# A change to a kernel

A Trainium2 kernel in Tile for eight cores. Each change is traced through the code before it is run; then its result is given, and at the end why.

## The inputs

From the reference program:

~~~python
D_MODEL = 2048
BATCH = 1
SEQ = 256
DEPTH = 1
CHUNK = 64
N_META = 16
D_MIX = D_MODEL
ATTN_WIDTH = D_MIX // 2
N_DIFF_HEADS = 8
DIFF_HEAD_DIM = ATTN_WIDTH // (2 * N_DIFF_HEADS)
V_HEAD_DIM = 2 * DIFF_HEAD_DIM
ROT_DIM = DIFF_HEAD_DIM // 4
ROPE_THETA = 500000.0
Q_BLOCK = 128
SSD_WIDTH = D_MIX - ATTN_WIDTH
SSD_HEAD_DIM = 64
N_SSD_HEADS = SSD_WIDTH // SSD_HEAD_DIM
N_SSD_GROUPS = 2
HEADS_PER_GROUP = N_SSD_HEADS // N_SSD_GROUPS
D_STATE = 128
CONV_WIDTH = 4
CONV_DIM = SSD_WIDTH + 2 * N_SSD_GROUPS * D_STATE
D_FF = 5632
EPS = 1e-6
IN_PROJ_DIM = 3 * ATTN_WIDTH + SSD_WIDTH + CONV_DIM + N_SSD_HEADS
kernel_name = "hymba_diffattn_ssd_macaron_block"
_first_inputs = setup_float32
~~~

The reference program's inputs, by name, type and shape, before any split over the cores:

~~~text
x: bfloat16 [1, 256, 2048]
meta_tokens: bfloat16 [16, 2048]
ffn1_norm: bfloat16 [1, 2048]
ffn1_w_gate: bfloat16 [1, 2048, 5632]
ffn1_w_up: bfloat16 [1, 2048, 5632]
ffn1_w_down: bfloat16 [1, 5632, 2048]
mix_norm: bfloat16 [1, 2048]
w_in: bfloat16 [1, 2048, 5648]
q_norm: bfloat16 [1, 64]
k_norm: bfloat16 [1, 64]
lambda_q1: bfloat16 [1, 64]
lambda_k1: bfloat16 [1, 64]
lambda_q2: bfloat16 [1, 64]
lambda_k2: bfloat16 [1, 64]
attn_out_norm: bfloat16 [1, 128]
conv_w: bfloat16 [1, 4, 1536]
conv_b: bfloat16 [1, 1536]
dt_bias: bfloat16 [1, 16]
a_log: bfloat16 [1, 16]
d_skip: bfloat16 [1, 16]
ssd_norm: bfloat16 [1, 1024]
w_out: bfloat16 [1, 2048, 2048]
ffn2_norm: bfloat16 [1, 2048]
ffn2_w_gate: bfloat16 [1, 2048, 5632]
ffn2_w_up: bfloat16 [1, 2048, 5632]
ffn2_w_down: bfloat16 [1, 5632, 2048]
~~~

## The kernel

This version passes the check below. Parts that the changes do not touch are left out, as marked.

~~~python
from contextlib import ExitStack
import numpy as np
import ml_dtypes
from concourse import mybir
import concourse.bass as bass
F32 = mybir.dt.float32
BF = mybir.dt.bfloat16
AF = mybir.ActivationFunctionType
OP = mybir.AluOpType
AX = mybir.AxisListType
RG = [list(range(8))]
T = 272
NM = 16
TS = (0, 16, 144)
# ... lines 15 to 18 left out
def input_shard_spec():
    c = ("core_a", "core_b", "hbm")
    col = (None, None, c)
    return {
        "ffn1_w_gate": col, "ffn1_w_up": col, "ffn1_w_down": (None, c, None),
        "ffn2_w_gate": col, "ffn2_w_up": col, "ffn2_w_down": col,
        "w_out": col,
    }
def _consts():
# ... lines 28 to 34 stand in the diff
    blk[64:, 64:] = 1.0 / 64
    perm = np.zeros((128, 128), np.float32)
    for b in (0, 64):
        for i in range(8):
            perm[b + 8 + i, b + i] = 1.0
            perm[b + i, b + 8 + i] = 1.0
    am = np.zeros((128, 64), np.float32)
    am[:64, :] = NEG
    big = np.concatenate([ident, ct, -negm, blk, perm, am], axis=1).astype(bf)
    inv = np.power(500000.0, -np.arange(0, 16, 2, dtype=np.float32) / 16)
    ang = np.arange(T, dtype=np.float32)[:, None] * inv[None, :]
    cos, sin = np.cos(ang).T, np.sin(ang).T
    C = np.ones((128, T), np.float32)
    S = np.zeros((128, T), np.float32)
# ... lines 49 to 56 stand in the diff
    return big, rope
def kernel(tc, ins, outs):
    nc = tc.nc
    ET = mybir.EngineType
    with tc.manual_schedule(engines={ET.PE, ET.Activation, ET.Pool, ET.SP, ET.DVE}):
        _body(tc, nc, ins, outs)
def _body(tc, nc, ins, outs):
    big_np, rope_np = _consts()
    big_d = nc.inline_tensor(big_np, name="cbig")
    rope_d = nc.inline_tensor(rope_np, name="crope")
    TT = nc.vector.tensor_tensor
    TSc = nc.vector.tensor_scalar
    STT = nc.vector.scalar_tensor_tensor
    mm = nc.tensor.matmul
    with tc.sbuf_pool(name="wp", bufs=3) as wp, tc.sbuf_pool(name="cp", bufs=1) as cp, \
            tc.psum_pool(name="pp", bufs=8) as pp:
        fstack, mstack = ExitStack(), ExitStack()
        fp = fstack.enter_context(tc.sbuf_pool(name="fp", bufs=1))
        def ps(dt=F32):
            return pp.tile([128, 512] if dt == F32 else [128, 1024], dt, tag="ps", name="ps")
# ... lines 77 to 84 left out
        ssdall = cp.tile([128, 8, 256], BF, name="ssdall")
        meta_sb = attall[0:16, :, :].rearrange("p r f -> p (r f)")
        junk = ssdall[:].rearrange("p r f -> p (r f)")
        big = cp.tile([128, big_np.shape[1]], BF, name="big")
        rows1 = cp.tile([16, 128], BF, name="rows1")
        meta2 = cp.tile([128, 256], BF, name="meta2")
        nc.scalar.dma_start(out=big[:, 0:128], in_=big_d[:, 0:128])
        nc.scalar.dma_start(out=rows1[:], in_=ins["ffn1_norm"][0].rearrange("(k f) -> k f", f=128))
        nc.scalar.dma_start(out=meta2[:], in_=ins["meta_tokens"].rearrange("t (g f) -> (t g) f", g=8))
        def load_x(hf):
            for a in range(2):
                nc.sync.dma_start(out=x_sb[:, a, hf * 1024:hf * 1024 + 1024], in_=xv[:, a, hf * 1024:hf * 1024 + 1024])
# ... lines 97 to 106 stand in the diff
            d = nc.sync.dma_start(out=out, in_=in_)
            tot = cost
            for prev, c in reversed(stream):
                if tot + c > budget[0]:
                    sync_dep(d, prev)
                    break
                tot += c
# ... lines 114 to 118 left out
        def gu_parts(names):
            tiles = [wtile() for _ in names]
# ... lines 121 to 123 left out
        def load_d(name, after=None):
# ... lines 125 to 127 left out
            for R in range(8):
                wdma(v[:, R * 5:R * 5 + 5, :], s[R, 0:640, :].rearrange("(j p) c -> p j c", p=128), 1.0, after if R == 0 else None)
# ... lines 130 to 133 left out
        for lo, hi in ((0, 384), (384, 704)):
            for kg in range(0, 16, 4):
                if lo == 0 and kg == 4:
                    load_x(1)
                for v, s in zip((g1, u1), gus):
                    wdma(v[:, kg:kg + 4, lo:hi], s[:, kg:kg + 4, lo:hi], 1.1)
# ... lines 140 to 182 left out
        onesb = cp.tile([128, 128], BF, name="onesb")
        nc.vector.memset(onesb[:], 1.0)
        onesf = cp.tile([128, 128], F32, name="onesf")
        nc.vector.memset(onesf[:], 1.0)
        epsc = cp.tile([128, 1], F32, name="epsc")
# ... lines 188 to 200 left out
        nc.vector.tensor_copy(out=ident32[:], in_=ident)
        nc.scalar.preload_act_table_set("natural_log_exp_and_others")
        p = ps(BF)
        nc.tensor.transpose(p[:, 0:16], rows1[:], ident[0:16, 0:16])
# ... lines 205 to 207 left out
        p = ps(BF)
        for i in range(2):
            nc.tensor.transpose(p[:, i * 128:i * 128 + 128], meta2[:, i * 128:i * 128 + 128], ident)
            TT(out=xT[:].rearrange("p (g i) t -> p i g t", i=2)[:, i, :, 0:16],
               in0=p[:, i * 128:i * 128 + 128].rearrange("p (t g) -> p g t", g=8),
               in1=wf1[:].rearrange("p (g i) -> p i g", i=2)[:, i, :].unsqueeze(2).broadcast_to([128, 8, 16]), op=OP.mult)
        def build_xT(lo, hi):
            for g in range(lo, hi, 2):
                p = ps(BF)
                pv = p[:, 0:512].rearrange("p (a t) -> p a t", a=2)
                for i in range(2):
                    sl = slice((g + i) * 128, (g + i + 1) * 128)
                    nc.tensor.transpose(pv[:, i, 0:128], x_sb[:, 0, sl], ident)
                    nc.tensor.transpose(pv[:, i, 128:256], x_sb[:, 1, sl], ident)
                for i in range(2):
                    TSc(out=xT[:, g + i, 16:T], in0=pv[:, i, :], scalar1=wf1[:, g + i:g + i + 1], scalar2=None, op0=OP.mult)
        build_xT(0, 8)
        nc.scalar.activation(out=junk, in_=x_sb[:, 0, :], func=AF.Square, accum_out=ss[:, 1:2])
        nc.scalar.activation(out=junk, in_=x_sb[:, 1, :], func=AF.Square, accum_out=ss[:, 2:3])
        nc.scalar.activation(out=junk[0:16, :], in_=meta_sb, func=AF.Square, accum_out=ss[0:16, 0:1])
        def bcast_rows(r, n, out_sb, owns):
            dg = cp.tile([128, 3, 128], F32, tag="dg", name="dg", bufs=2)
            TT(out=dg[:, 0:n, :], in0=ident32[:].unsqueeze(1).broadcast_to([128, n, 128]),
               in1=r[:, 0:n].unsqueeze(2).broadcast_to([128, n, 128]), op=OP.mult)
            p = ps()
            for i, (a, b) in enumerate(owns):
                mm(p[:, a:b], lhsT=onesf[:], rhs=dg[:, i, 0:b - a], start=True, stop=True)
            nc.vector.tensor_copy(out=out_sb, in_=p[:, 0:owns[-1][1]])
        r1 = cp.tile([128, 3], F32, name="r1")
        nc.scalar.activation(out=r1[:], in_=ss[:], func=AF.Ln, scale=1.0 / 2048, bias=epsc[:])
        nc.scalar.activation(out=r1[:], in_=r1[:], func=AF.Exp, scale=-0.5)
        BX, BB, BC, BZ, BK, BQ, BV = range(7)
        h0 = cp.tile([128, 2, T], F32, name="h0")
        colv = cp.tile([128, 64], F32, name="colv")
# ... lines 242 to 248 stand in the diff
        tabs = {BQ: cp.tile([128, 2, T], F32, name="tcsq"), BK: cp.tile([128, 2, T], F32, name="tcsk")}
        xr = {b: cp.tile([128, T + 3], BF, name="xr%d" % b) for b in (BX, BB, BC)}
        vtok = cp.tile([128, 3, 128], BF, name="vtok")
        xdt = cp.tile([128, 3, 2, 64], BF, name="xdt")
        def prep_pe():
            p = ps(BF)
            nc.tensor.transpose(p[:, 0:64], rows[:], ident[0:64, 0:64])
            nc.vector.tensor_copy(out=colv[:], in_=p[:, 0:64])
            p = ps(BF)
            pv = p[:, 0:2 * T].rearrange("p (a t) -> p a t", a=2)
            for i in range(2):
                sl = slice(i * 128, i * 128 + 128)
                nc.tensor.transpose(pv[:, i, 0:16], mo[:, sl], ident[0:16, 0:16])
# ... lines 262 to 275 stand in the diff
            lv = lamv[:].rearrange("p (a b) d -> p a b d", b=2)
            TT(out=lt[:], in0=lv[:, :, 0, :], in1=lv[:, :, 1, :], op=OP.mult)
            nc.vector.tensor_reduce(out=ls[:], in_=lt[:], axis=AX.X, op=OP.add)
            nc.scalar.activation(out=aexp[:], in_=hvf[:, 2:4], func=AF.Exp)
            elam = cp.tile([128, 2], F32, name="elam")
            nc.scalar.activation(out=elam[:], in_=ls[:], func=AF.Exp)
            nlam = cp.tile([128, 1], F32, name="nlam")
            TT(out=nlam[:], in0=elam[:, 1:2], in1=elam[:, 0:1], op=OP.subtract)
            TSc(out=nlam[:], in0=nlam[:], scalar1=-0.2, scalar2=None, op0=OP.add)
            lab = cp.tile([128, 1], F32, name="lab")
            STT(out=lab[:], in0=nlam[:], scalar=-1.0, in1=nlam[:], op0=OP.mult, op1=OP.max)
            TSc(out=lab[:], in0=lab[:], scalar1=1.0, scalar2=None, op0=OP.max)
            nc.vector.reciprocal(out=sca[:, 0:1], in_=lab[:])
            TT(out=sca[:, 1:2], in0=sca[:, 0:1], in1=nlam[:], op=OP.mult)
            TSc(out=lab[:], in0=sca[:, 0:1], scalar1=sca[:, 0:1], scalar2=EPS, op0=OP.mult, op1=OP.mult)
            TSc(out=sca[:, 2:3], in0=lab[:], scalar1=1e-37, scalar2=None, op0=OP.max)
            TSc(out=lab[:], in0=sca[:, 0:1], scalar1=1.8446743e19, scalar2=None, op0=OP.mult)
            TT(out=sca[:, 3:4], in0=lab[:], in1=lab[:], op=OP.mult)
        def prep_rest():
            nc.vector.tensor_copy(out=dsk[0:64, :], in_=hvf[0:64, 4:5])
            nc.vector.tensor_copy(out=dsk[64:128, :], in_=hvf[64:128, 5:6])
            for i in range(12):
                TSc(out=dgc[:, i, :], in0=ident, scalar1=col(22 + i), scalar2=None, op0=OP.mult)
            for b in (BX, BB, BC):
                nc.vector.memset(xr[b][:, 0:3], 0.0)
            nc.vector.memset(vtok[:, 0, :], 0.0)
# ... lines 302 to 308 stand in the diff
            sg = gs
            R = rows_
            TT(out=gs[0:R, 0:N], in0=pg, in1=rbc[0:R, :], op=OP.mult)
            nc.scalar.activation(out=sg[0:R, 0:N], in_=gs[0:R, 0:N], func=AF.Silu)
            TT(out=us[0:R, 0:N], in0=pu, in1=(rbc[64:128, :] if R == 64 else rbc), op=OP.mult)
            TT(out=out, in0=sg[0:R, 0:N], in1=us[0:R, 0:N], op=OP.mult)
            if out2 is not None:
                TT(out=out2, in0=sg[0:R, 0:N], in1=us[0:R, 0:N], op=OP.mult)
        def bc(cc, sem, out, in_):
            return cc.remote_dma_broadcast_einops(out, in_, remote_sem=sem, repeat="R p f -> S p R f")
        def send_act(cc, j, N, act, aall, ahalf):
            if j < 5:
                bc(cc, cc.sems[j], aall[:, j, :, 0:N], act[:, j, 0:N])
            else:
                bc(cc, cc.sems[5], ahalf[0:64, 1:9, 0:N], act[0:64, 5, 0:N])
                bc(cc, cc.sems[6], ahalf[64:128, 0:8, 0:N], act[0:64, 5, 0:N])
        def wait_act(cc, N, aall, ahalf):
            for j in range(5):
                cc.wait_inc(cc.sems[j], 16, acquire=[aall[:, j, :, 0:N]])
            cc.wait_inc(cc.sems[5], 16, acquire=[ahalf[0:64, 1:9, 0:N]])
            cc.wait_inc(cc.sems[6], 16, acquire=[ahalf[64:128, 0:8, 0:N]])
        def kof(aall, ahalf):
            return [(R * 5 + j, aall[:, j, R, :]) for j in range(5) for R in range(8)] + \
                   [(40 + s, ahalf[:, 2 * s + 1, :]) for s in range(4)]
        hpay = [cp.tile([128, T], BF, name="hpay%d" % i) for i in range(2)]
        hall = [cp.tile([128, 8, T], BF, name="hall%d" % i) for i in range(2)]
        hst = cp.tile([1, T], F32, name="hst")
        hstall = cp.tile([8, T], F32, name="hstall")
        hsq = [cp.tile([128, T], BF, name="hsq%d" % i) for i in range(2)]
        def h_send(cc, sem, i, psum, half_w, base_w, scalar, base, h, N):
            last = STT(out=hpay[i][:, 0:N], in0=psum, scalar=half_w, in1=base_w, op0=OP.mult, op1=OP.add)
            bc(cc, sem, hall[i][:, :, 0:N], hpay[i][:, 0:N])
            STT(out=h, in0=psum, scalar=scalar, in1=base, op0=OP.mult, op1=OP.add)
            nc.scalar.activation(out=hsq[i][:, 0:N], in_=h, func=AF.Square)
            return last
        def st_send(cc, sem, sqs, N, st, stall):
            p = ps()
            for i, q in enumerate(sqs):
                mm(p[0:1, 0:N], lhsT=onesb[:, 0:1], rhs=q, start=(i == 0), stop=(i == len(sqs) - 1))
            nc.vector.tensor_copy(out=st[:, 0:N], in_=p[0:1, 0:N])
            cc.remote_dma_broadcast_einops(stall[:, 0:N], st[:, 0:N], remote_sem=sem, repeat="R p f -> S (R p) f")
        def st_rows(stall, N, width, out):
            p = ps()
            mm(p[:, 0:N], lhsT=onesf[0:8, :], rhs=stall[:, 0:N], start=True, stop=True)
            nc.scalar.activation(out=out, in_=p[:, 0:N], func=AF.Ln, scale=1.0 / width, bias=epsc[:])
            nc.scalar.activation(out=out, in_=out, func=AF.Exp, scale=-0.5)
            return p
# ... lines 356 to 365 left out
        rbc2 = cp.tile([128, T], F32, name="rbc2")
        with tc.collective(replica_groups=RG, shared_outs=[parr[0][:], parr[1][:], hall[0][:], hall[1][:], hstall[:]], sems=5) as cc:
            pgu = [ps() for _ in range(6)]
            for kg in range(0, 16, 4):
                if kg == 4:
                    build_xT(8, 16)
                if kg == 12:
                    prep_lam()
                    nc.scalar.preload_act_table_set("silu_and_others")
                    bcast_rows(r1, 3, rbc1[:], OWN)
                for j in range(3):
                    for i, w in enumerate((g1, u1)):
                        for k in range(kg, kg + 4):
                            mm(pgu[2 * j + i][:, 0:T], lhsT=w[:, k, j * 128:j * 128 + 128], rhs=xT[:, k, :],
# ... lines 380 to 384 left out
            ctab, stab = rope[:, 0:T], rope[:, T:2 * T]
            valid = rope[:, 2 * T:2 * T + 6]
            wdt = cp.tile([128, 16, 2], BF, name="wdt")
            wv = ins["w_in"][0].rearrange("(r h p) f -> h p r f", p=128, h=2)
            winv = win[:].rearrange("p (r h) f -> p h r f", h=2)
            offs = {BQ: pid * 128, BK: pid * 128 + 1024, BV: pid * 128 + 2048, BZ: pid * 128 + 3072,
                    BX: pid * 128 + 4096, BB: grp * 128 + 5120, BC: grp * 128 + 5376}
            for half in range(2):
                if half == 1:
                    budget[0] = 2.2
                    wdma(wdt[:], ins["w_in"][0].rearrange("(k p) f -> p k f", p=128)[:, :, bass.ds(pid * 2 + 5632, 2)], 0.9)
                    wdma(rope[:], rope_d[:, :], 0.85)
                for b in ((BK, BZ, BQ, BV, BX, BB, BC) if half == 0 else (BK, BQ, BV, BX, BB, BC, BZ)):
                    for rg in (0, 4):
                        wdma(winv[:, half, rg:rg + 4, b * 128:(b + 1) * 128], wv[half, :, rg:rg + 4, bass.ds(offs[b], 128)], 0.75)
# ... lines 400 to 405 left out
            for j in range(3, 5):
                pg, pu = ps(), ps()
                for q, w in ((pg, g1), (pu, u1)):
                    for k in range(16):
                        mm(q[:, 0:T], lhsT=w[:, k, j * 128:j * 128 + 128], rhs=xT[:, k, :], start=(k == 0), stop=(k == 15))
                ffn_act(pg[:, 0:T], pu[:, 0:T], rbc1[:], T, act[:, j, :])
                if j == 3:
                    prep_pe()
                    prep_rest()
# ... lines 415 to 422 stand in the diff
                mm(pg[64:128, 0:T], lhsT=u1[:, k, 640:704], rhs=xT[:, k, :], start=(k == 0), stop=(k == 15))
            ffn_act(pg[0:64, 0:T], pg[64:128, 0:T], rbc1[:], T, act[0:64, 5, :], rows_=64, out2=act[64:128, 6, :])
            budget[0] = 3.4
            (g2, u2), gus = gu_parts(("ffn2_w_gate", "ffn2_w_up"))
            def gu2_load(half, after=None):
                for rg in range(0, 8, 2):
                    for v, s in zip((g2, u2), gus):
                        vv = v.rearrange("p (r h) f -> p h r f", h=2)
                        sv = s.rearrange("p (r h) f -> p h r f", h=2)
                        wdma(vv[:, half, rg:rg + 2, :], sv[:, half, rg:rg + 2, :], 1.1, after)
            gu2_load(0)
            def main(t):
                p = ps()
                for j in range(5):
                    mm(p[:, 0:T], lhsT=d1v[:, j, t * 128:t * 128 + 128], rhs=act[:, j, :], start=(j == 0), stop=False)
                return p
            def tails(t, pair):
                for i in range(2):
                    mm(pair[i][:, 0:T], lhsT=d1h[:, t * 128:t * 128 + 128], rhs=act[:, 5 + i, :], start=False, stop=True)
                ch, d = t % 2, t // 2
                nc.vector.tensor_copy(out=part[ch][:, d, :], in_=pair[0][:, 0:T])
                nc.scalar.activation(out=part[ch][:, d + 4, :], in_=pair[1][:, 0:T], func=AF.Copy)
            def a2a(ch):
                cc.remote_dma_broadcast_einops(parr[ch][:], part[ch][:], remote_sem=cc.sems[ch], rearrange="R p S f -> S p R f")
                cc.wait_inc(cc.sems[ch], 16, acquire=[parr[ch][:]])
            def total(ch):
                pd = ps()
                for R in range(8):
                    mm(pd[:, 0:T], lhsT=ident, rhs=parr[ch][:, R, :], start=(R == 0), stop=(R == 7))
                h_send(cc, cc.sems[2 + ch], ch, pd[:, 0:T], wsc[:, ch:ch + 1], h0w[:, ch, :], 0.5, h0[:, ch, :], h1[:, ch, :], T)
                cc.wait_inc(cc.sems[2 + ch], 16, acquire=[hall[ch][:]])
            nc.scalar.preload_act_table_set("natural_log_exp_and_others")
# ... lines 455 to 471 left out
            mp = mstack.enter_context(tc.sbuf_pool(name="mp", bufs=1, reuse_waits="tile"))
            tp = mp
            c0 = {b: (16 if b in (BQ, BZ) else 0) for b in range(7)}
            pin, pofs = {}, {}
            for b in (BX, BB, BC, BZ, BK, BV):
                pin[b], pofs[b] = ps(), 0
            pin[BQ], pofs[BQ] = pin[BZ], 256
# ... lines 479 to 579 stand in the diff
            dte = tp.tile([128, 6], F32, name="dte")
# ... lines 581 to 592 stand in the diff
            TT(out=dtm[:].rearrange("p a b -> p (a b)"), in0=dtt[:], in1=valid, op=OP.mult)
            da = tp.tile([128, 3, 2], F32, name="da")
            TT(out=da[:], in0=dtm[:], in1=aexp[:].unsqueeze(1).broadcast_to([128, 3, 2]), op=OP.mult)
            dhl = tp.tile([128, 2, 6], BF, name="dhl")
# ... lines 597 to 611 stand in the diff
                for s in range(2):
                    nc.vector.reciprocal(out=l[:, s:s + 1], in_=sm[qt, s][:])
                TT(out=l[:], in0=l[:], in1=sca[:, 0:2], op=OP.mult)
                TSc(out=E[qt, 1][:, 0:nk], in0=E[qt, 1][:, 0:nk], scalar1=l[:, 1:2], scalar2=None, op0=OP.mult)
# ... lines 616 to 650 stand in the diff
                nkt = 2 + qt
# ... lines 652 to 678 stand in the diff
                    mm(po[:, 0:128], lhsT=wT[:, c, qt * 128:qt * 128 + 128], rhs=vtok[:, c, :], start=(c == 0), stop=(c == 1 + qt))
                nc.scalar.activation(out=oj[:], in_=po[:, 0:128], func=AF.Square, accum_out=os_[:, qt:qt + 1])
                nc.vector.tensor_copy(out=ob[:, qt, :], in_=po[:, 0:128])
            ov = tp.tile([128, 2], F32, name="ov")
            TSc(out=ov[:], in0=os_[:], scalar1=1.0 / 128, scalar2=sca[:, 2:3], op0=OP.mult, op1=OP.add)
            orr = tp.tile([128, 2], F32, name="orr")
# ... lines 685 to 703 stand in the diff
                for c, (o, a, b) in enumerate(offs_):
                    mm(py[h * 64:h * 64 + 64, a:b], lhsT=xdt[:, c, h, :], rhs=mt[h][:, o:o + b - a], start=(c == 0), stop=(c == 2),
# ... lines 706 to 715 stand in the diff
            cc.wait_inc(cc.sems[2], 16, acquire=[attall[:]])
            cc.wait_inc(cc.sems[0], 16, acquire=[ssdall[:]])
            cc.wait_inc(cc.sems[1], 16, acquire=[sstall[:]])
        rbc3 = cp.tile([128, 256], F32, name="rbc3")
        rbc4 = cp.tile([128, 256], F32, name="rbc4")
        psd = [ps(), ps()]
        pat = [ps(), ps()]
        h2 = cp.tile([128, 2, 256], F32, name="h2")
        pb = [ps() for _ in range(4)]
# ... lines 725 to 727 left out
        def gu_pass(half, j):
            for i, w in enumerate((g2, u2)):
                for R in range(8):
                    k = 2 * R + half
                    mm(acc(j, i), lhsT=w[:, k, j * 128:j * 128 + 128], rhs=hall[half][:, R, 0:256],
                       start=(half == 0 and R == 0 and i == 0), stop=(half == 1 and R == 7 and i == 1), skip_group_check=True)
        def gu_half(half):
            for R in range(8):
                k = 2 * R + half
                for i, w in enumerate((g2, u2)):
                    mm(pb[5][i * 64:i * 64 + 64, 0:256], lhsT=w[:, k, 640:704], rhs=hall[half][:, R, 0:256],
                       start=(half == 0 and R == 0), stop=(half == 1 and R == 7))
        with tc.collective(replica_groups=RG, shared_outs=[hall[0][:], hall[1][:], hstall[:]], sems=3) as cc:
# ... lines 741 to 743 left out
            for ot in range(2):
                for R in range(8):
                    mm(pat[ot][:, 0:256], lhsT=wout[:, R, ot * 128:ot * 128 + 128], rhs=attall[:, R, :], start=(R == 0), stop=(R == 7))
                TT(out=tr[:, ot, :], in0=pat[ot][:, 0:256], in1=h1[:, ot, 16:T], op=OP.add)
                nc.scalar.activation(out=trw[:, ot, :], in_=tr[:, ot, :], func=AF.Copy, scale=col(18 + ot))
            st_rows(sstall, 256, 1024, rbc3[:])
            for ot in range(2):
                for R in range(8):
                    mm(psd[ot][:, 0:256], lhsT=wout[:, 8 + R, ot * 128:ot * 128 + 128], rhs=ssdall[:, R, :], start=(R == 0), stop=(R == 7))
                TT(out=sd[:, ot, :], in0=psd[ot][:, 0:256], in1=rbc3[:], op=OP.mult)
                sent = h_send(cc, cc.sems[ot], ot, sd[:, ot, :], col(18 + ot), trw[:, ot, :], 1.0, tr[:, ot, :], h2[:, ot, :], 256)
                cc.wait_inc(cc.sems[ot], 16, acquire=[hall[ot][:, :, 0:256]])
# ... lines 756 to 758 left out
            f2 = fstack.enter_context(tc.sbuf_pool(name="f2", bufs=1, reuse_waits="tile"))
# ... lines 760 to 767 left out
            st_send(cc, cc.sems[2], [q[:, 0:256] for q in hsq], 256, hst, hstall)
            cc.wait_inc(cc.sems[2], 16, acquire=[hstall[:, 0:256]])
# ... lines 770 to 774 left out
        with tc.collective(replica_groups=RG, shared_outs=[aall[:], ahalf[:], fin[:]], sems=9) as cc:
# ... lines 776 to 782 left out
            wait_act(cc, 256, aall, ahalf)
# ... lines 784 to 792 left out
            for a in range(2):
# ... lines 794 to 797 left out
                bc(cc, cc.sems[7 + a], fin[:, a, :, :], fino[:, a, :])
                cc.wait_inc(cc.sems[7 + a], 16, acquire=[fin[:, a, :, :]])
                nc.sync.dma_start(out=outv[:, a, :], in_=fin[:, a, :, :].rearrange("p r f -> p (r f)"))
        fstack.close()
~~~

## The check

Each version is built for the chip and then run in the instruction-level simulator with its race detector on. The run must end, and the outputs must be finite and agree with the reference within bounds. A version can fail by a data race, a semaphore race, a deadlock, NaN or inf, wrong values, a read of memory that it has not written, or a refusal by the build. The simulator fills memory that was never written with NaN and refuses most reads of bytes that still belong to an earlier tile. Tile gives a tile its slot at its first write; tiles of one tag take their slots in the order in which the code first writes them, while other ready work may be reordered; a deadlock over slots is found when the kernel is built.

## Change 1, to the kernel above

~~~diff
--- before.py
+++ after.py
@@ -28,7 +28,7 @@
     bf = ml_dtypes.bfloat16
     ident = np.eye(128, dtype=np.float32)
     tri = np.triu(np.ones((128, 128), np.float32))
-    ct = np.concatenate([tri, np.ones((128, 256), np.float32)], axis=1)
+    ct = np.concatenate([tri, np.ones((128, 128), np.float32), tri, tri - 1.0], axis=1)
     negm = np.where(tri > 0, 0.0, NEG).astype(np.float32)
     blk = np.zeros((128, 128), np.float32)
     blk[:64, :64] = 1.0 / 64
@@ -49,8 +49,8 @@
     for b in (0, 64):
         C[b:b + 8] = cos
         C[b + 8:b + 16] = cos
-        S[b:b + 8] = -sin
-        S[b + 8:b + 16] = sin
+        S[b:b + 8] = sin
+        S[b + 8:b + 16] = -sin
     valid = np.ones((128, 8), np.float32)
     valid[16:, 0:2] = 0.0
     rope = np.concatenate([C, S, valid], axis=1).astype(np.float32)
@@ -97,10 +97,11 @@
         load_x(0)
         ident = big[:, 0:128]
         ct = big[:, 128:512]
-        posm = big[:, 512:640]
-        blk = big[:, 640:768]
-        perm = big[:, 768:896]
-        am = big[:, 896:960]
+        trim = big[:, 512:640]
+        posm = big[:, 640:768]
+        blk = big[:, 768:896]
+        perm = big[:, 896:1024]
+        am = big[:, 1024:1088]
         stream = []
         budget = [6.0]
         def wdma(out, in_, cost, after=None):
@@ -242,7 +243,6 @@
         def col(i):
             return colv[:, i:i + 1]
         dgc = cp.tile([128, 12, 128], BF, name="dgc")
-        wpr = cp.tile([128, 2], F32, name="wpr")
         hvf = cp.tile([128, 6], F32, name="hvf")
         ls = cp.tile([128, 2], F32, name="ls")
         dsk = cp.tile([128, 1], F32, name="dsk")
@@ -262,14 +262,8 @@
                 nc.tensor.transpose(pv[:, i, 16:144], xo[:, 0, sl], ident)
                 nc.tensor.transpose(pv[:, i, 144:272], xo[:, 1, sl], ident)
             nc.vector.tensor_copy(out=h0[:], in_=pv)
-            nc.vector.tensor_copy(out=wn[:], in_=colv[:, 37:39])
-        wn = cp.tile([128, 2], BF, name="wn")
         aexp = cp.tile([128, 2], F32, name="aexp")
         sca = cp.tile([128, 4], F32, name="sca")
-        def prep_pe2():
-            p = ps()
-            mm(p[:, 0:2], lhsT=perm, rhs=wn[:], start=True, stop=True)
-            nc.vector.tensor_copy(out=wpr[:], in_=p[:, 0:2])
         def prep_lam():
             nc.vector.tensor_copy(out=hvf[:], in_=hv[:])
             lt = cp.tile([128, 2, 64], F32, name="lt")
@@ -302,7 +296,7 @@
         def prep_tabs():
             for i, (b, sc) in enumerate(((BQ, 0.125), (BK, 1.0))):
                 TSc(out=tabs[b][:, 0, :], in0=ctab, scalar1=col(37 + i), scalar2=sc, op0=OP.mult, op1=OP.mult)
-                TSc(out=tabs[b][:, 1, :], in0=stab, scalar1=wpr[:, i:i + 1], scalar2=sc, op0=OP.mult, op1=OP.mult)
+                TSc(out=tabs[b][:, 1, :], in0=stab, scalar1=col(37 + i), scalar2=sc, op0=OP.mult, op1=OP.mult)
         def ffn_act(pg, pu, rbc, N, out, rows_=128, out2=None):
             gs = cp.tile([128, T], F32, tag="gs", name="gs", bufs=2)
             us = cp.tile([128, T], F32, tag="us", name="us", bufs=2)
@@ -415,8 +409,6 @@
                     TSc(out=wsc[:, 0:2], in0=colv[:, 16:18], scalar1=0.5, scalar2=None, op0=OP.mult)
                     for i in range(2):
                         TSc(out=h0w[:, i, :], in0=h0[:, i, :], scalar1=col(16 + i), scalar2=None, op0=OP.mult)
-                else:
-                    prep_pe2()
             pg = ps()
             for k in range(16):
                 mm(pg[0:64, 0:T], lhsT=g1[:, k, 640:704], rhs=xT[:, k, :], start=(k == 0), stop=(k == 15))
@@ -479,101 +471,77 @@
             wid = {b: T - c0[b] for b in range(7)}
             def pv_(b):
                 return pin[b][:, pofs[b]:pofs[b] + wid[b]]
-            def w_blk(half, b):
-                for R in range(8):
+            def w_blk(half, b, lo=0, hi=8):
+                for R in range(lo, hi):
                     mm(pv_(b), lhsT=win[:, 2 * R + half, b * 128:b * 128 + 128], rhs=hall[half][:, R, c0[b]:T],
                        start=(half == 0 and R == 0 and b != BQ), stop=(half == 1 and R == 7), skip_group_check=(b in (BQ, BZ)))
             for b in (BK, BZ, BQ, BV, BX, BB, BC):
                 if b == BV:
                     total(1)
-                w_blk(0, b)
+                w_blk(0, b, 0, 3)
                 if b == BX:
                     st_send(cc, cc.sems[4], [q[:] for q in hsq], T, hst, hstall)
                     cc.wait_inc(cc.sems[4], 16, acquire=[hstall[:]])
+                w_blk(0, b, 3, 8)
         xc = {}
         with tc.collective(replica_groups=RG, shared_outs=[attall[:], ssdall[:], sstall[:]], sems=3) as cc:
+            misc = st_rows(hstall, T, 2048, rbc2[:])
             w_blk(1, BK)
-            prow = st_rows(hstall, T, 2048, rbc2[:])
+            for c in range(3):
+                mm(misc[:, 300 + c:301 + c], lhsT=rbc2[0:1, TS[c]:TS[c] + 128], rhs=onesf[0:1, 0:1], start=(c == 0), stop=True,
+                   skip_group_check=True)
+            def dt_raw(c):
+                for half in range(2):
+                    for R in range(8):
+                        mm(misc[:, 310 + 2 * c:312 + 2 * c], lhsT=hall[half][:, R, TS[c]:TS[c] + 128], rhs=wdt[:, 2 * R + half, :],
+                           start=False, stop=(half == 1 and R == 7), skip_group_check=True)
+            dt_raw(0)
             w_blk(1, BQ)
-            w_blk(1, BV)
-            qs, qb, sq, rq, t1, qk = ({} for _ in range(6))
+            dt_raw(1)
+            qs, sq, rq, u_, v_, qk = ({} for _ in range(6))
             for b in (BK, BQ):
                 a0 = c0[b]
                 qs[b] = tp.tile([128, T], F32, name="qs%d" % b)
                 TT(out=qs[b][:, a0:T], in0=pv_(b), in1=rbc2[:, a0:T], op=OP.mult)
                 sq[b] = tp.tile([128, T], BF, name="sq%d" % b)
                 nc.scalar.activation(out=sq[b][:, a0:T], in_=qs[b][:, a0:T], func=AF.Square)
-                qb[b] = tp.tile([128, T], BF, name="qb%d" % b)
-                nc.gpsimd.tensor_copy(out=qb[b][:, a0:T], in_=qs[b][:, a0:T])
-                t1[b] = tp.tile([128, T], F32, name="t1%d" % b)
-                nc.gpsimd.tensor_tensor(out=t1[b][:, a0:T], in0=qs[b][:, a0:T], in1=tabs[b][:, 0, a0:T], op=OP.mult)
+                u_[b] = tp.tile([128, T], BF, name="u%d" % b)
+                nc.gpsimd.tensor_tensor(out=u_[b][:, a0:T], in0=qs[b][:, a0:T], in1=tabs[b][:, 0, a0:T], op=OP.mult)
+                v_[b] = tp.tile([128, T], BF, name="v%d" % b)
+                TT(out=v_[b][:, a0:T], in0=qs[b][:, a0:T], in1=tabs[b][:, 1, a0:T], op=OP.mult)
+            def norm_mm(b, pn, pr, one_bank):
+                a0 = c0[b]
+                mm(pn, lhsT=blk, rhs=sq[b][:, a0:T], start=True, stop=True, skip_group_check=one_bank)
+                mm(pr, lhsT=ident, rhs=u_[b][:, a0:T], start=not one_bank, stop=False, skip_group_check=one_bank)
+                mm(pr, lhsT=perm, rhs=v_[b][:, a0:T], start=False, stop=True, skip_group_check=one_bank)
+            def norm_act(b, pn):
+                a0 = c0[b]
+                rq[b] = tp.tile([128, T], F32, name="rq%d" % b)
+                nc.scalar.activation(out=rq[b][:, a0:T], in_=pn, func=AF.Ln, bias=epsc[:])
+                nc.scalar.activation(out=rq[b][:, a0:T], in_=rq[b][:, a0:T], func=AF.Exp, scale=-0.5)
+            def norm_dve(b, pr):
+                a0 = c0[b]
+                qk[b] = tp.tile([128, T], BF, name="qk%d" % b)
+                TT(out=qk[b][:, a0:T], in0=pr, in1=rq[b][:, a0:T], op=OP.mult)
+            w_blk(1, BV, 0, 4)
+            p1, p2 = ps(), ps()
+            norm_mm(BK, p1[:, 0:T], p2[:, 0:T], False)
+            norm_act(BK, p1[:, 0:T])
+            w_blk(1, BV, 4, 8)
+            dt_raw(2)
             vs = tp.tile([128, T], BF, name="vs")
             TT(out=vs[:], in0=pv_(BV), in1=rbc2[:], op=OP.mult)
-            p1, p2 = {}, {}
-            p1[BK], p2[BK] = ps(), ps()
-            mm(p1[BK][:, 0:T], lhsT=blk, rhs=sq[BK][:], start=True, stop=True)
-            mm(p2[BK][:, 0:T], lhsT=perm, rhs=qb[BK][:], start=True, stop=True)
+            pq = ps()
+            norm_mm(BQ, pq[:, 0:256], pq[:, 256:512], True)
+            norm_act(BQ, pq[:, 0:256])
+            rcol = tp.tile([128, 3], F32, name="rcol")
+            nc.vector.tensor_copy(out=rcol[:], in_=misc[:, 300:303])
+            dtr = tp.tile([128, 3, 2], F32, name="dtr")
+            TT(out=dtr[:], in0=misc[:, 310:316].rearrange("p (a b) -> p a b", b=2), in1=rcol[:].unsqueeze(2).broadcast_to([128, 3, 2]), op=OP.mult)
+            norm_dve(BK, p2[:, 0:T])
+            TT(out=dtr[:], in0=dtr[:], in1=hvf[:, 0:2].unsqueeze(1).broadcast_to([128, 3, 2]), op=OP.add)
             w_blk(1, BX)
-            pq = ps()
-            mm(pq[:, 0:256], lhsT=blk, rhs=sq[BQ][:, 16:T], start=True, stop=False, skip_group_check=True)
-            mm(pq[:, 256:512], lhsT=perm, rhs=qb[BQ][:, 16:T], start=False, stop=True, skip_group_check=True)
-            def norm_rope(b, sqp, rotp):
-                a0 = c0[b]
-                rq[b] = tp.tile([128, T], F32, name="rq%d" % b)
-                nc.scalar.activation(out=rq[b][:, a0:T], in_=sqp, func=AF.Ln, bias=epsc[:])
-                nc.scalar.activation(out=rq[b][:, a0:T], in_=rq[b][:, a0:T], func=AF.Exp, scale=-0.5)
-                t2 = tp.tile([128, T], F32, tag="t2", name="t2", bufs=2)
-                TT(out=t2[:, a0:T], in0=rotp, in1=tabs[b][:, 1, a0:T], op=OP.mult)
-                TT(out=t1[b][:, a0:T], in0=t1[b][:, a0:T], in1=t2[:, a0:T], op=OP.add)
-                qk[b] = tp.tile([128, T], BF, name="qk%d" % b)
-                TT(out=qk[b][:, a0:T], in0=t1[b][:, a0:T], in1=rq[b][:, a0:T], op=OP.mult)
-            norm_rope(BK, p1[BK][:, 0:T], p2[BK][:, 0:T])
-            norm_rope(BQ, pq[:, 0:256], pq[:, 256:512])
-            for c in range(3):
-                mm(prow[:, 300 + c:301 + c], lhsT=rbc2[0:1, TS[c]:TS[c] + 128], rhs=onesf[0:1, 0:1], start=True, stop=True)
-            pdt = ps()
-            def dt_raw(c):
-                for half in range(2):
-                    for R in range(8):
-                        mm(pdt[:, 2 * c:2 * c + 2], lhsT=hall[half][:, R, TS[c]:TS[c] + 128], rhs=wdt[:, 2 * R + half, :],
-                           start=(half == 0 and R == 0), stop=(half == 1 and R == 7))
-            w_blk(1, BB)
-            dt_raw(0)
-            dt_raw(1)
             TT(out=xr[BX][:, 3:], in0=pv_(BX), in1=rbc2[:], op=OP.mult)
-            rcol = tp.tile([128, 3], F32, name="rcol")
-            nc.vector.tensor_copy(out=rcol[:], in_=prow[:, 300:303])
-            p = ps(BF)
-            pv = p[:, 0:384].rearrange("p (a t) -> p a t", a=3)
-            for c in range(3):
-                nc.tensor.transpose(pv[:, c, :], vs[:, TS[c]:TS[c] + 128], ident)
-            nc.scalar.activation(out=vtok[0:16, 0, :], in_=pv[0:16, 0, :], func=AF.Copy)
-            nc.scalar.activation(out=vtok[:, 1:3, :], in_=pv[:, 1:3, :], func=AF.Copy)
-            wT = tp.tile([128, 3, 256], BF, name="wT")
-            wat, scs, mx, E, sm = {}, {}, {}, {}, {}
-            for qt in range(2):
-                nk = 144 if qt == 0 else 272
-                sc = [ps(), ps()]
-                for s in range(2):
-                    mm(sc[s][:, 0:nk], lhsT=qk[BQ][s * 64:s * 64 + 64, TS[qt + 1]:TS[qt + 1] + 128],
-                       rhs=qk[BK][s * 64:s * 64 + 64, 0:nk], start=True, stop=False)
-                for s in range(2):
-                    mm(sc[s][:, nk - 64:nk], lhsT=ident, rhs=am, start=False, stop=True)
-                scs[qt] = sc
-            for qt in range(2):
-                nk = 144 if qt == 0 else 272
-                for s in range(2):
-                    mx[qt, s] = tp.tile([128, 1], F32, name="mx%d%d" % (qt, s))
-                    nc.vector.tensor_reduce(out=mx[qt, s][:], in_=scs[qt][s][:, 0:nk], axis=AX.X, op=OP.max, negate=True)
-                    E[qt, s] = tp.tile([128, T], F32, name="E%d%d" % (qt, s))
-                    sm[qt, s] = tp.tile([128, 1], F32, name="sm%d%d" % (qt, s))
-                    nc.scalar.activation(out=E[qt, s][:, 0:nk], in_=scs[qt][s][:, 0:nk], func=AF.Exp, bias=mx[qt, s][:],
-                                         accum_out=sm[qt, s][:])
-            dt_raw(2)
-            w_blk(1, BC)
-            dtr = tp.tile([128, 3, 2], F32, name="dtr")
-            TT(out=dtr[:], in0=pdt[:, 0:6].rearrange("p (a b) -> p a b", b=2), in1=rcol[:].unsqueeze(2).broadcast_to([128, 3, 2]), op=OP.mult)
-            TT(out=dtr[:], in0=dtr[:], in1=hvf[:, 0:2].unsqueeze(1).broadcast_to([128, 3, 2]), op=OP.add)
             dtf = dtr[:].rearrange("p a b -> p (a b)")
             dta = tp.tile([128, 6], F32, name="dta")
             STT(out=dta[:], in0=dtf, scalar=-1.0, in1=dtf, op0=OP.mult, op1=OP.max)
@@ -581,12 +549,13 @@
             nc.scalar.activation(out=dte[:], in_=dta[:], func=AF.Exp, scale=-1.0)
             dtl = tp.tile([128, 6], F32, name="dtl")
             nc.scalar.activation(out=dtl[:], in_=dte[:], func=AF.Ln, bias=1.0)
-            nc.scalar.preload_act_table_set("silu_and_others")
-            w_blk(1, BZ)
-            TT(out=xr[BB][:, 3:], in0=pv_(BB), in1=rbc2[:], op=OP.mult)
-            TT(out=xr[BC][:, 3:], in0=pv_(BC), in1=rbc2[:], op=OP.mult)
-            zs = tp.tile([128, 256], F32, name="zs")
-            TT(out=zs[:], in0=pv_(BZ), in1=rbc2[:, 16:T], op=OP.mult)
+            norm_dve(BQ, pq[:, 256:512])
+            p = ps(BF)
+            pv = p[:, 0:384].rearrange("p (a t) -> p a t", a=3)
+            for c in range(3):
+                nc.tensor.transpose(pv[:, c, :], vs[:, TS[c]:TS[c] + 128], ident)
+            nc.scalar.activation(out=vtok[0:16, 0, :], in_=pv[0:16, 0, :], func=AF.Copy)
+            nc.scalar.activation(out=vtok[:, 1:3, :], in_=pv[:, 1:3, :], func=AF.Copy)
             dtt = tp.tile([128, 6], F32, name="dtt")
             STT(out=dtt[:], in0=dtf, scalar=0.0, in1=dtl[:], op0=OP.max, op1=OP.add)
             dtm = tp.tile([128, 3, 2], F32, name="dtm")
@@ -597,15 +566,59 @@
             daf = da[:].rearrange("p a b -> p (a b)")
             nc.vector.tensor_copy(out=dhl[:, 0, :], in_=daf)
             TT(out=dhl[:, 1, :], in0=daf, in1=dhl[:, 0, :], op=OP.subtract)
-            for i, b in enumerate((BX, BB, BC)):
+            w_blk(1, BB)
+            wT = tp.tile([128, 3, 256], BF, name="wT")
+            wat, scs, mx, E, sm = {}, {}, {}, {}, {}
+            p = ps()
+            scs[0] = [p[:, 0:144], p[:, 144:288]]
+            scs[1] = [ps()[:, 0:T] for _ in range(2)]
+            for qt in range(2):
+                nk = 144 if qt == 0 else 272
+                for s in range(2):
+                    mm(scs[qt][s], lhsT=qk[BQ][s * 64:s * 64 + 64, TS[qt + 1]:TS[qt + 1] + 128],
+                       rhs=qk[BK][s * 64:s * 64 + 64, 0:nk], start=(qt == 1 or s == 0), stop=False, skip_group_check=True)
+                for s in range(2):
+                    mm(scs[qt][s][:, nk - 64:nk], lhsT=ident, rhs=am, start=False, stop=True, skip_group_check=True)
+            TT(out=xr[BB][:, 3:], in0=pv_(BB), in1=rbc2[:], op=OP.mult)
+            for qt in range(2):
+                nk = 144 if qt == 0 else 272
+                for s in range(2):
+                    mx[qt, s] = tp.tile([128, 1], F32, name="mx%d%d" % (qt, s))
+                    nc.vector.tensor_reduce(out=mx[qt, s][:], in_=scs[qt][s], axis=AX.X, op=OP.max, negate=True)
+                    E[qt, s] = tp.tile([128, T], F32, name="E%d%d" % (qt, s))
+                    sm[qt, s] = tp.tile([128, 1], F32, name="sm%d%d" % (qt, s))
+                    nc.scalar.activation(out=E[qt, s][:, 0:nk], in_=scs[qt][s], func=AF.Exp, bias=mx[qt, s][:],
+                                         accum_out=sm[qt, s][:])
+            for c in range(3):
+                for h in range(2):
+                    mm(misc[:, 320 + 2 * c:322 + 2 * c], lhsT=(trim if c == 0 else ct[:, 0:128]), rhs=dhl[:, h, 2 * c:2 * c + 2],
+                       start=(c == 0 and h == 0), stop=(h == 1), skip_group_check=True)
+            parow = {}
+            def rows_cs(h):
                 p = ps()
-                for j in range(4):
-                    mm(p[:, 0:T], lhsT=dgc[:, 4 * i + j, :], rhs=xr[b][:, j:j + T], start=(j == 0), stop=(j == 3))
-                xc[b] = tp.tile([128, T], BF, name="xc%d" % b)
-                nc.scalar.activation(out=xc[b][:], in_=p[:, 0:T], func=AF.Silu, bias=col(34 + i))
-            zg = tp.tile([128, 256], BF, name="zg")
-            nc.scalar.activation(out=zg[:], in_=zs[:], func=AF.Silu)
-            nc.scalar.preload_act_table_set("natural_log_exp_and_others")
+                parow[h] = p
+                for hl in range(2):
+                    mm(p[:, 0:384], lhsT=dhl[:, hl, 2 + h:3 + h].broadcast_to([128, 128]), rhs=ct, start=(hl == 0), stop=False,
+                       skip_group_check=True)
+                for off in (128, 384):
+                    for hl in range(2):
+                        mm(p[:, off:off + 128], lhsT=dhl[:, hl, 4 + h:5 + h].broadcast_to([128, 128]), rhs=ct[:, 0:128], start=False,
+                           stop=False, skip_group_check=True)
+                for off in (256, 384):
+                    mm(p[:, off:off + 128], lhsT=ident, rhs=posm, start=False, stop=(off == 384), skip_group_check=True)
+            rows_cs(0)
+            rows_cs(1)
+            w_blk(1, BC)
+            acol = tp.tile([128, 6], F32, name="acol")
+            nc.vector.tensor_copy(out=acol[:], in_=misc[:, 320:326])
+            TT(out=xr[BC][:, 3:], in0=pv_(BC), in1=rbc2[:], op=OP.mult)
+            mt = [tp.tile([128, 640], BF, name="mt%d" % h) for h in range(2)]
+            dec = [tp.tile([128, 640], BF, name="dec%d" % h) for h in range(2)]
+            for h in range(2):
+                for c, src, dst, w in ((0, 0, 0, 256), (1, 256, 256, 128), (1, 128, 384, 128), (2, 384, 512, 128)):
+                    nc.scalar.activation(out=dec[h][:, dst:dst + w], in_=parow[h][:, src:src + w], func=AF.Exp, scale=-1.0,
+                                         bias=acol[:, 2 * c + h:2 * c + h + 1])
+            nc.scalar.preload_act_table_set("silu_and_others")
             def weights(qt):
                 nk = 144 if qt == 0 else 272
                 l = tp.tile([128, 2], F32, tag="l", name="l", bufs=2)
@@ -616,35 +629,14 @@
                 w = tp.tile([128, T], BF, tag="wat", name="wat", bufs=2)
                 STT(out=w[:, 0:nk], in0=E[qt, 0][:, 0:nk], scalar=l[:, 0:1], in1=E[qt, 1][:, 0:nk], op0=OP.mult, op1=OP.add)
                 wat[qt] = w
-            pc = ps()
-            combos = {0: ((0, 0),), 1: ((0, 1), (1, 0)), 2: ((0, 1), (1, 1), (2, 0))}
-            for c in range(3):
-                lst = [(w, full, h) for (w, full) in combos[c] for h in range(2)]
-                for n, (w, full, h) in enumerate(lst):
-                    mm(pc[:, 2 * c:2 * c + 2], lhsT=(onesb[:] if full else ct[:, 0:128]), rhs=dhl[:, h, 2 * w:2 * w + 2],
-                       start=(n == 0), stop=(n == len(lst) - 1))
-            acol = tp.tile([128, 6], F32, name="acol")
-            nc.vector.tensor_copy(out=acol[:], in_=pc[:, 0:6])
-            parow = {}
-            def rows_cs(h):
-                p = ps()
-                parow[h] = p
-                segs = [(0 + h, ct[:, 128:384], 0, 256), (2 + h, ct[:, 0:256], 0, 256), (4 + h, ct[:, 0:128], 128, 256)]
-                n = 0
-                for off in (0, 256):
-                    for (idx, rhs, a, b) in segs:
-                        for hl in range(2):
-                            mm(p[:, off + a:off + b], lhsT=dhl[:, hl, idx:idx + 1].broadcast_to([128, 128]), rhs=rhs,
-                               start=(n == 0), stop=False, skip_group_check=True)
-                            n += 1
-                for off in (256, 384):
-                    mm(p[:, off:off + 128], lhsT=ident, rhs=posm, start=False, stop=(off == 384), skip_group_check=True)
-            rows_cs(0)
             weights(0)
             weights(1)
-            os_ = tp.tile([128, 2], F32, name="os")
-            ob = tp.tile([128, 2, 128], BF, name="ob")
-            oj = tp.tile([128, 128], F32, name="oj")
+            for i, b in enumerate((BX, BB, BC)):
+                p = ps()
+                for j in range(4):
+                    mm(p[:, 0:T], lhsT=dgc[:, 4 * i + j, :], rhs=xr[b][:, j:j + T], start=(j == 0), stop=(j == 3))
+                xc[b] = tp.tile([128, T], BF, name="xc%d" % b)
+                nc.scalar.activation(out=xc[b][:], in_=p[:, 0:T], func=AF.Silu, bias=col(34 + i))
             for qt in range(2):
                 p = ps(BF)
                 pv = p[:, 0:384].rearrange("p (a t) -> p a t", a=3)
@@ -652,27 +644,16 @@
                 for c in range(nkt):
                     nc.tensor.transpose(pv[:, c, :], wat[qt][:, TS[c]:TS[c] + 128], ident)
                 nc.vector.tensor_copy(out=wT[:, 0:nkt, qt * 128:qt * 128 + 128], in_=pv[:, 0:nkt, :])
-            gt = tp.tile([128, 640], BF, name="gt")
-            pg_ = ps()
-            for c in range(2):
-                mm(pg_[:, c * 256:c * 256 + 256], lhsT=xc[BB][:, TS[c]:TS[c] + 128], rhs=xc[BC][:, 16:T], start=(c == 0), stop=(c == 1),
-                   skip_group_check=True)
-            nc.scalar.activation(out=gt[:, 0:512], in_=pg_[:, 0:512], func=AF.Copy)
-            pg2 = ps()
-            mm(pg2[:, 0:128], lhsT=xc[BB][:, TS[2]:TS[2] + 128], rhs=xc[BC][:, 144:T], start=True, stop=True)
-            nc.scalar.activation(out=gt[:, 512:640], in_=pg2[:, 0:128], func=AF.Copy)
+            w_blk(1, BZ)
+            zs = tp.tile([128, 256], F32, name="zs")
+            TT(out=zs[:], in0=pv_(BZ), in1=rbc2[:, 16:T], op=OP.mult)
             px = ps(BF)
             pv = px[:, 0:384].rearrange("p (a t) -> p a t", a=3)
             for c in range(3):
                 nc.tensor.transpose(pv[:, c, :], xc[BX][:, TS[c]:TS[c] + 128], ident)
-            TT(out=xdt[:], in0=px[:, 0:384].rearrange("p (a h f) -> p a h f", a=3, h=2),
-               in1=dtm[:].unsqueeze(3).broadcast_to([128, 3, 2, 64]), op=OP.mult)
-            mt = [tp.tile([128, 640], BF, name="mt%d" % h) for h in range(2)]
-            dec = [tp.tile([128, 640], BF, name="dec%d" % h) for h in range(2)]
-            def decays(h):
-                for c, src, dst, w in ((0, 0, 0, 256), (1, 256, 256, 128), (1, 128, 384, 128), (2, 384, 512, 128)):
-                    nc.scalar.activation(out=dec[h][:, dst:dst + w], in_=parow[h][:, src:src + w], func=AF.Exp, scale=-1.0,
-                                         bias=acol[:, 2 * c + h:2 * c + h + 1])
+            os_ = tp.tile([128, 2], F32, name="os")
+            ob = tp.tile([128, 2, 128], BF, name="ob")
+            oj = tp.tile([128, 128], F32, name="oj")
             for qt in range(2):
                 po = ps()
                 for c in range(2 + qt):
@@ -685,19 +666,32 @@
             nc.gpsimd.tensor_tensor(out=orr[:], in0=ov[:], in1=mhalf[:, 0:2], op=OP.pow)
             gk = tp.tile([128, 2], F32, name="gk")
             TSc(out=gk[:], in0=os_[:], scalar1=sca[:, 3:4], scalar2=None, op0=OP.is_le)
-            rows_cs(1)
-            decays(0)
+            TT(out=xdt[:], in0=px[:, 0:384].rearrange("p (a h f) -> p a h f", a=3, h=2),
+               in1=dtm[:].unsqueeze(3).broadcast_to([128, 3, 2, 64]), op=OP.mult)
+            gt = tp.tile([128, 640], BF, name="gt")
+            pg_ = ps()
+            for c in range(2):
+                mm(pg_[:, c * 256:c * 256 + 256], lhsT=xc[BB][:, TS[c]:TS[c] + 128], rhs=xc[BC][:, 16:T], start=(c == 0), stop=(c == 1),
+                   skip_group_check=True)
+            pg2 = ps()
+            mm(pg2[:, 0:128], lhsT=xc[BB][:, TS[2]:TS[2] + 128], rhs=xc[BC][:, 144:T], start=True, stop=True)
+            nc.scalar.activation(out=gt[:, 0:512], in_=pg_[:, 0:512], func=AF.Copy)
+            nc.scalar.activation(out=gt[:, 512:640], in_=pg2[:, 0:128], func=AF.Copy)
+            zg = tp.tile([128, 256], F32, name="zg")
+            nc.scalar.activation(out=zg[:], in_=zs[:], func=AF.Silu)
+            zgw = tp.tile([128, 256], F32, name="zgw")
+            nc.scalar.activation(out=zgw[:], in_=zg[:], func=AF.Copy, scale=col(21))
+            nc.scalar.preload_act_table_set("natural_log_exp_and_others")
             TT(out=mt[0][:], in0=dec[0][:], in1=gt[:], op=OP.mult)
-            decays(1)
             atp = tp.tile([128, 256], BF, name="atp")
             pt = ps()
             for qt in range(2):
                 dgo = tp.tile([128, 128], BF, tag="dgo", name="dgo", bufs=2)
                 TSc(out=dgo[:], in0=ident, scalar1=orr[:, qt:qt + 1], scalar2=gk[:, qt:qt + 1], op0=OP.mult, op1=OP.mult)
                 mm(pt[:, qt * 128:qt * 128 + 128], lhsT=ob[:, qt, :], rhs=dgo[:], start=True, stop=True)
+            TT(out=mt[1][:], in0=dec[1][:], in1=gt[:], op=OP.mult)
             TSc(out=atp[:], in0=pt[:, 0:256], scalar1=col(20), scalar2=0.8, op0=OP.mult, op1=OP.mult)
             bc(cc, cc.sems[2], attall[:], atp[:])
-            TT(out=mt[1][:], in0=dec[1][:], in1=gt[:], op=OP.mult)
             py = ps()
             offs_ = ((0, 0, 256), (256, 0, 256), (512, 128, 256))
             for h in range(2):
@@ -706,10 +700,10 @@
                        skip_group_check=True)
             yg = tp.tile([128, 256], F32, name="yg")
             STT(out=yg[:], in0=xc[BX][:, 16:T], scalar=dsk[:], in1=py[:, 0:256], op0=OP.mult, op1=OP.add)
+            ssp = tp.tile([128, 256], BF, name="ssp")
+            TT(out=ssp[:], in0=yg[:], in1=zgw[:], op=OP.mult)
+            bc(cc, cc.sems[0], ssdall[:], ssp[:])
             TT(out=yg[:], in0=yg[:], in1=zg[:], op=OP.mult)
-            ssp = tp.tile([128, 256], BF, name="ssp")
-            TSc(out=ssp[:], in0=yg[:], scalar1=col(21), scalar2=None, op0=OP.mult)
-            bc(cc, cc.sems[0], ssdall[:], ssp[:])
             ysq = tp.tile([128, 256], BF, name="ysq")
             nc.scalar.activation(out=ysq[:], in_=yg[:], func=AF.Square)
             st_send(cc, cc.sems[1], [ysq[:]], 256, sst, sstall)
~~~

### Trace

1. The diff, in order.
- `_consts`: `ct` becomes 512 wide (tri, ones, tri, tri-1), and the `S` signs swap.
- Views of `big`: `trim` is added, and later views move up by 128.
- `wpr`, `wn` and `prep_pe2` go. `prep_tabs` uses `col(37 + i)` for both tables.
- `w_blk` gains `lo`/`hi`, and `st_send` moves inside BX.
- The `st_rows` bank is kept as `misc` and also takes row columns 300, dt 310 and acol 320.
- Rope moves onto the PE with `u_`, `v_` and `norm_mm`.
- Scores for qt 0 share one `ps` tile.
- `rows_cs` and `acol` get a new origin.
- Conv, BZ and gate are reordered, and `zgw` is added.
- Tag `ps` has 8 slots. No semaphore index changes.

2. Constants. `big` is ident 0:128, ct 128:640, posm 640:768, blk 768:896, perm 896:1024, am 1024:1088. `ct = big[:, 128:512]` is tri, ones, tri, and `trim = big[:, 512:640]` is tri-1. Every view matches the concatenation. The DMA for `big[:, 128:]` is in left-out lines, so its end column is not judged.

3. Rope. `perm[b + 8 + i, b + i]` gives out[b+i] = v[b+8+i], where `v_` = q·w·S and the new S[b+8+i] is -sin. That is -sin·q[8+i]·w[8+i], as the old `wpr` form gave. The other half gives +sin. Removing `wn` leaves no printed reader. The arithmetic agrees.

4. `norm_mm`. For BK, p1 and p2 are separate banks, each with a start. For BQ, `pq[:, 0:256]` starts and clears the bank's bits. The ident matmul into 256:512 with start False then overwrites, and the perm matmul adds. All operands are bf16 with K=128. `norm_dve` has one PSUM input. The gpsimd multiply writing `u_` touches SBUF only.

5. `misc`. The c=0 matmul at column 300 has start and clears the bits; 301 and 302 then overwrite. `dt_raw` at 310 never starts: its first write overwrites a clear bit, and 15 more add. Could the start at 320 (`c == 0 and h == 0`) harm earlier columns? It clears bits, not data, and no later matmul adds to 300:316. Does `dtr` read dt_raw(2)'s output? That call is printed earlier, so yes. The new columns hold correct sums.

6. Decay. `acol` for c=0 is cum0-total0, for c=1 cum1, for c=2 cum2. In `rows_cs`, columns 0:128 hold cum1 and 128:256 hold total1+cum2. Columns 256:384 hold cum1+mask and 384:512 hold cum2+mask. The `dec` pieces pair c=0 with 0:256, c=1 with 256 and 128, c=2 with 384. Each difference has a common origin. Column 384's first write finds a clear bit and overwrites. Values agree with the old total-based form.

7. Slots. Pins BX, BB, BC, BZ/BQ, BK, BV make 6, and `misc` makes 7. p1 takes the eighth, and p2 takes BK's slot once `qs[BK]` has read it. `pq` takes BV's slot after `vs`, or p1's after Ln. At the scores: BB, BC, BZ, misc plus three score tiles is 7. parow0 is the eighth, and parow1 takes BB's slot, freed by `xr[BB]`, which precedes the reductions on VectorE. The vtok tile is freed by the two ACT copies. No wait cycle appears.

8. Scores. The old code had `sc = [ps(), ps()]`, one bank per s. The new code has `p = ps()` and `scs[0] = [p[:, 0:144], p[:, 144:288]]`; 288 fp32 is 1152 bytes, one bank.
- Trip qt=0, s=0: lhsT is `qk[BQ][0:64, 16:144]`, output columns 0:144, start True.
- Trip qt=0, s=1: lhsT is `qk[BQ][64:128, ...]`, output columns 144:288, start False. The bits are clear, so it overwrites; the accumulation itself is right.
- Trip qt=1: two further tiles, separate banks.

But s=0 uses array rows 0-63 and s=1 rows 64-127. Are these writes to one bank kept apart? They are adjacent in the PE stream, K=64 each, and write the same 128 partitions. The Trainium skill's PSUM page says different row tiles cannot access one bank at once, that software must synchronise them, and that two such writes into one bank × quadrant raise a collision. Its TensorE page says row tiles on different row groups run concurrently, their starts about 4 ns apart. Tile gives two TensorE instructions queue order only, which does not cover differing row tiles of one tiling mode; a PSUM tile for each of these two would keep them apart. No matmul or wait stands between the two. Both operands (`qk[BQ]`, `qk[BK]`) are ready for s=1 as soon as they are for s=0. At 144 columns each they overlap. This is a PSUM bank conflict that no printed line closes.

9. Other places with partial rows. `misc` takes K=8 and then K=1, both starting at row 0, hence one row tile; `dt_raw` is K=128. The `am` matmuls are K=128 across all rows. `py` splits h over output partitions 0:64 and 64:128, which are column tiles with K=128. The qt=1 pair has two banks. Only qt=0 crosses row tiles in a bank.

10. Tail. `zgw` is written by ACT Copy with `scale=col(21)` before `ssp` reads it. `ssp` reads `yg` before the in-place multiply on the same engine, and Tile tracks that. yg·zg·w is unchanged. The Squares for `os_` now run under the silu set; whether that set holds Square is not stated, and the result is a load at worst. tp loses `qb`, `t1`, `t2` (5440 bytes) and gains `u_`, `v_`, `zgw` and a wider `zg` (3712), so space shrinks.

11. Weighing. Rope, decay, bits and slots close. The one open fault is step 8: two row tiles write one bank with nothing between them, met at qt=0 on every schedule since PE order is fixed. What is uncertain is whether the detector models concurrent row tiles; if not, the values come out right. The forecast is a PSUM bank conflict.

Verdict before the run: it fails with a data race (chance of passing: 27 in 100).

### Result

The version failed with a data race.

~~~text
concourse.bass_interp.WorkerRaceCondition: Worker process crashed during simulation: 1 (exit code 1), 2 (exit code 1), 3 (exit code 1), 4 (exit code 1), 5 (exit code 1), 6 (exit code 1), 7 (exit code 1)
Worker 1 raised bass_rust.PsumBankConflict: PSUM bank conflict (core 0): PE WRITE(ps_1065) and the earlier PE WRITE(ps_1065) both use PSUM bank 3, partitions 0-31, and nothing orders them: the earlier instruction is PE instruction #1027 and engine PE is only synchronized with PE instructions through #1003. PSUM collision: two Tensor Engine matmuls from different row tiles (stationary operands at SBUF partitions 0 and 64, tiling mode 64x128) write the same PSUM bank quadrant (partitions 0-127 and 0-127) without ordering. The PE array runs different row tiles of one tiling mode concurrently; on  [cut]
Prior Instruction I-1068 :  PE Matmult out=[dt.float32@ps_1065_set:[[512, 128], [1, 144]]] in=[dt.bfloat16@qk4_1021_set:[[272, 64], [1, 144]], dt.bfloat16@qk5_1039_set+16:[[272, 64], [1, 128]]] start_tensor_calc=True stop_tensor_calc=False tile_size=(64, 128) tile_position=(0, 0) ldweights=False  layer=timed_kernel
Current Instruction I-1069 :  PE Matmult out=[dt.float32@ps_1065_set+144:[[512, 128], [1, 144]]] in=[dt.bfloat16@qk4_1021_set+17408:[[272, 64], [1, 144]], dt.bfloat16@qk5_1039_set+17424:[[272, 64], [1, 128]]] start_tensor_calc=False stop_tensor_calc=False tile_size=(64, 128) tile_position=(64, 0) ldweights=False  layer=timed_kernel
Prior Instruction Traceback:
File "kernel.py", line 62, in kernel
_body(tc, nc, ins, outs)
File "kernel.py", line 578, in _body
mm(scs[qt][s], lhsT=qk[BQ][s * 64:s * 64 + 64, TS[qt + 1]:TS[qt + 1] + 128],
~~~

## Trying a fix

Step 8 found this: `ps_1065` is the one tile behind `scs[0]`. Instructions I-1068 and I-1069 are its s=0 and s=1 matmuls, at tile positions (0, 0) and (64, 0), both writing bank 3. Each needs its own bank and start; the message's tail is cut.

~~~diff
--- before.py
+++ after.py
@@ -570,6 +570,5 @@
             wT = tp.tile([128, 3, 256], BF, name="wT")
             wat, scs, mx, E, sm = {}, {}, {}, {}, {}
-            p = ps()
-            scs[0] = [p[:, 0:144], p[:, 144:288]]
+            scs[0] = [ps()[:, 0:144] for _ in range(2)]
             scs[1] = [ps()[:, 0:T] for _ in range(2)]
             for qt in range(2):
@@ -577,7 +576,7 @@
                 for s in range(2):
                     mm(scs[qt][s], lhsT=qk[BQ][s * 64:s * 64 + 64, TS[qt + 1]:TS[qt + 1] + 128],
-                       rhs=qk[BK][s * 64:s * 64 + 64, 0:nk], start=(qt == 1 or s == 0), stop=False, skip_group_check=True)
+                       rhs=qk[BK][s * 64:s * 64 + 64, 0:nk], start=True, stop=False)
                 for s in range(2):
-                    mm(scs[qt][s][:, nk - 64:nk], lhsT=ident, rhs=am, start=False, stop=True, skip_group_check=True)
+                    mm(scs[qt][s][:, nk - 64:nk], lhsT=ident, rhs=am, start=False, stop=True)
             TT(out=xr[BB][:, 3:], in0=pv_(BB), in1=rbc2[:], op=OP.mult)
             for qt in range(2):
~~~

Two live tiles never share a bank, so no score pair crosses row tiles in one. The new risk is slots: BB, BC, BZ and `misc` plus four scores make exactly 8. `parow[0]` then takes BB's slot after `xr[BB]`, and `parow[1]` takes the first score's after its Exp; neither waits on later PE work. What weighs against a pass is a fault the crash hid later, such as bf16 rope error or a left-out line. A pass is likely. Chance of passing: 82 in 100.

The patched version passed the check.

The run confirms that the row-tile conflict is gone and that the eight-slot count builds; the patched version was not run on a chip. The patch cures the fault. It gives up the shared bank at qt=0, so `rows_cs(0)` waits for `xr[BB]` and `rows_cs(1)` for the first Exp. Dropping `skip_group_check=True` from the score matmuls was not tested alone. No other printed place needs the mend.

## Why change 1 failed

The rule is that PE queue order does not separate two row tiles of one tiling mode: their writes to one bank and quadrant need separate banks or a synchronisation. It comes from the message and from the Trainium skill's PSUM page, which reports the collision error on the chip, so a chip is harmed too. Before the change, `sc = [ps(), ps()]` protected these lines.

The trace in hindsight. The forecast of a data race was right, for the right cause. Step 8 decided it and holds, as does step 9, which finds no second place.

The result settles step 11's doubt: the detector does model row tiles. Step 7 counted three score tiles, which was right for the failing version; the patched version has four, and its slots still close.

Step 10's count holds on recounting: `qb` 2 × 544, `t1` 2 × 1088 and `t2`, with two buffers, 2 × 1088 make 5440 bytes; `u_` and `v_` 4 × 544, `zgw` 1024 and `zg` 512 more make 3712.

Step 2 left the `big` load to unprinted lines. The patched version keeps the constants, rope, `misc` and decay of steps 2 to 6 and passes, so the outputs that rest on them lie within the bounds.

To carry over. When a change packs several matmul outputs into one PSUM bank, compare the start partitions of their stationary operands: outputs from different row tiles of one tiling mode that fall in one quadrant of the bank need separate banks or a synchronisation between them, since PE queue order does not keep them apart.
